# A change to a kernel

A Trainium2 kernel in Tile. Each change is traced through the code before it is run; then its result is given, and at the end why.

## The inputs

From the reference program:

~~~python
D_MODEL = 2048
BATCH = 1
SEQ = 256
DEPTH = 1
CONV_WIDTH = D_MODEL // 2
CONV_K = 3
HEAD_DIM = 128
ATTN_WIDTH = D_MODEL // 2
N_HEADS = ATTN_WIDTH // HEAD_DIM
D_FF = 4 * D_MODEL
BLOCK_Q = 128
EPS = 1e-6
SPLIT_SIZES = (CONV_WIDTH, CONV_WIDTH, CONV_WIDTH,
               ATTN_WIDTH, ATTN_WIDTH, ATTN_WIDTH,
               N_HEADS, D_MODEL, D_MODEL)
IN_COLS = sum(SPLIT_SIZES)
SPLIT_POINTS = tuple(int(v) for v in np.cumsum(SPLIT_SIZES)[:-1])
ATTN_WIDTH_2 = D_MODEL // 2
ATTN_HEAD_DIM = 128
N_ATTN_HEADS = ATTN_WIDTH_2 // ATTN_HEAD_DIM
SSM_WIDTH = D_MODEL - ATTN_WIDTH_2
SSM_HEAD_DIM = 64
N_SSM_HEADS = SSM_WIDTH // SSM_HEAD_DIM
N_SSM_GROUPS = 2
SSM_HEADS_PER_GROUP = N_SSM_HEADS // N_SSM_GROUPS
D_STATE = 128
SSM_CONV = 4
SSM_CHUNK = 256
SSM_CONV_CH = SSM_WIDTH + 2 * N_SSM_GROUPS * D_STATE
MOBA_BLOCK = 256
MOBA_TOPK = 3
MOBA_Q_CHUNK = 32
REL_BUCKETS = 32
REL_MAX_DIST = 128
FFN_DIM = 5632
FFN_CONV = 3
_drawn_inputs = setup_inputs
def setup_inputs(seed=0):
    out = dict(first_inputs(seed))
    for name, value in second_inputs(seed + 1).items():
        if name != "x":
            out[name + "_2"] = value
    return out
def setup_inputs(seed=0):
    import zlib
    import numpy as np
    out = dict(_drawn_inputs(seed))
    spreads = {}
    factors = {'g_mix': 2.786,
     'b_gate': 8.0,
     'g_mlp': 3.231,
     'g_final': 2.797,
     'b_ada_2': 3.964,
     'norm_mix_g_2': 3.108,
     'rel_bias_2': 3.818,
     'attn_norm_g_2': 5.19,
     'conv_ssm_b_2': 32.357,
     'd_skip_2': 196.433,
     'ssm_norm_g_2': 5.956,
     'norm_ffn_g_2': 3.938,
     'conv_ffn_b_2': 21.662}
    for name, (base, spread) in spreads.items():
        noise = np.random.default_rng([zlib.crc32(name.encode()), seed]).standard_normal(out[name].shape)
        drawn = base * np.exp(spread * noise) if base else spread * noise
        out[name] = __import__('jax').numpy.asarray(drawn.astype(out[name].dtype))
    for name, factor in factors.items():
        out[name] = (out[name] * factor).astype(out[name].dtype)
    return out
~~~

## The kernel

This version passes the check below. Parts that the changes do not touch are left out, as marked.

~~~python
from contextlib import ExitStack
import concourse.bass as bass
import concourse.tile as tile
from concourse import mybir
from concourse._compat import with_exitstack
F32 = mybir.dt.float32
FR = mybir.dt.float32r
AF = mybir.ActivationFunctionType
OP = mybir.AluOpType
AX = mybir.AxisListType
P = 128
S = 256
D = 2048
KT = D // P
EPS = 1e-6
NEG = -1.0e30
SCALE = 128.0 ** -0.5
N_FF = 16
N_UP = 22
VEC = {}
_o = 0
for _n, _w in (("b_gate", 32), ("conv_w", 24), ("g_mlp", 16), ("b_ada", 96),
# ... lines 23 to 26 left out
    _o += _w
NVEC = _o
@with_exitstack
def body(ctx: ExitStack, tc: tile.TileContext, x_d, xT_d, vec_d, con_d, rel_d, relc_d, gfin_d, c_d, fg_d,
         wf_d, wdt_d, win_d, wv_d, wco_d, wao_d, wmix_d, wff1_d, wff2_d, wada_d, win2_d, wv2_d, wout_d, wup_d,
         wdn_d, rscr, xscr, out):
    nc = tc.nc
    V, A, T, G = nc.vector, nc.scalar, nc.tensor, nc.gpsimd
    cp = ctx.enter_context(tc.tile_pool(name="cp", bufs=1))
    wp = ctx.enter_context(tc.tile_pool(name="wp", bufs=3))
    sb = ctx.enter_context(tc.tile_pool(name="sb", bufs=1))
    tp = ctx.enter_context(tc.tile_pool(name="tp", bufs=2))
    acc = ctx.enter_context(tc.tile_pool(name="acc", bufs=2, space=bass.MemoryType.PSUM))
    smp = ctx.enter_context(tc.tile_pool(name="smp", bufs=4, space=bass.MemoryType.PSUM))
    def bank(name):
        return smp.tile([P, 512], F32, tag="sm", name=name)
    def q4(shape, name, dt=F32):
        return sb.tile(shape, dt, tag="q4", bufs=7, name=name)
    def a16(name, dt=FR):
        return sb.tile([P, 8, 2, S], dt, tag="a16", bufs=1, name=name)
    def r8(name, shape=(P, D)):
        return sb.tile(list(shape), F32, tag="r8", bufs=2, name=name)
    def load(dst, src):
        tc.keep_in_program_order(nc.sync.dma_start(dst, src))
    def act_chunk(name, i):
        hl = sb.tile([P, 4, 2, S], FR, tag="act", bufs=4, name=f"{name}A{i}")
        return hl[:, :, 0, :], hl[:, :, 1, :], hl
    xv = x_d.rearrange("(t p) d -> p t d", p=P)
    xTg = sb.tile([P, 16 + KT * S], F32, tag="xs", name="xT")
    xT = xTg[:, 16:].rearrange("p (k s) -> p k s", k=KT)
    vec = cp.tile([P, NVEC], F32, name="vec")
    con = cp.tile([P, 1152], F32, name="con")
    ident = con[:, 0:128]
    c_bc = r8("c_bc")
    utri = con[:, 128:256]
    gmask = con[:, 128:512]
    ones = con[:, 384:512]
    slow = con[:, 512:640]
    cmask = con[:, 640:1024]
    flip = con[:, 1024:1152]
    def vc(name, i):
        return vec[:, VEC[name] + i:VEC[name] + i + 1]
    mhalf = cp.tile([P, 2], F32, name="mhalf")
    V.memset(mhalf, -0.5)
    warm = cp.tile([P, 2], F32, name="warm")
    A.activation(warm, mhalf, AF.Square)
    n_ada = [0]
    n_pc = [0]
    mod = cp.tile([P, 96], F32, name="mod")
    def ada():
        i = n_ada[0]
        n_ada[0] += 1
        w = wp.tile([P, D], F32, tag="wraw", name=f"wada{i}")
        load(w, wada_d[i])
        V.scalar_tensor_tensor(w, w, 1.0, c_bc, op0=OP.mult, op1=OP.mult,
                               accum_out=mod[:, i:i + 1])
    def piece(src, parts=1, feed=None, extra=None, nt=4, hold=None):
        n_pc[0] += 1
        if n_ada[0] < 96 and n_pc[0] > 18 and n_ada[0] < (n_pc[0] - 18) * 0.47:
            ada()
        raw = wp.tile([P, 2048], F32, tag="wraw", name=f"wraw{n_pc[0]}")
        if extra is None:
            h = wp.tile([P, 2048], FR, tag="wH", name=f"wH{n_pc[0]}")
            l = wp.tile([P, 2048], FR, tag="wL", name=f"wL{n_pc[0]}")
        else:
            hl = a16(f"wHL{n_pc[0]}").rearrange("p k b s -> p (k b s)")
            h, l = hl[:, 0:2048], hl[:, 2048:4096]
        if feed is None:
            load(raw, src)
        else:
            for i in range(4):
                feed(i)
                load(raw[:, i * 512:(i + 1) * 512], src[:, i * 512:(i + 1) * 512])
        w = 2048 // parts
        for i in range(parts):
            sl = slice(i * w, (i + 1) * w)
            A.activation(h[:, sl], raw[:, sl], AF.Copy)
            ins = V.tensor_tensor(l[:, sl], raw[:, sl], h[:, sl].bitcast(F32), op=OP.subtract)
            if hold is not None and i == 0:
                behind(ins, hold)
        return h.rearrange("p (k n) -> p k n", k=nt), l.rearrange("p (k n) -> p k n", k=nt)
    def mm(o, l, r, first, last):
        return T.matmul(o, l, r, start=first, stop=last, skip_group_check=True)
    def behind(ins, prev):
        tc.add_manual_dep(ins.ins, prev.ins.name,
                          mybir.DependencyInfo(mybir.DependencyClass.NoSync, mybir.DependencyReason.DATA),
                          reason="behind")
    last_mm = [None]
    def bblock(W, nb, acts, name, dst, post=None, pre=None, nk=None, parts=1, feed=None, scale=None,
               mid=None):
        nk = nk or len(acts) // 8
        for hf in range(2):
            ps = acc.tile([P, 2, 512], F32, tag="acc", name=f"{name}_{hf}")
            for kg in range(nk):
                if pre is not None and hf == 0:
                    pre(kg)
                fd = feed if hf == 0 and kg == 0 else None
                h, l = piece(W[2 * nb + hf, kg], parts if hf == 0 or kg == nk - 1 else 1, fd, nt=8)
                last = kg == nk - 1
                xs = acts[8 * kg:8 * kg + 8]
                def hi(k, n):
                    mm(ps[:, n, :], h[:, k, n * P:(n + 1) * P], xs[k][2], kg == 0 and k == 0, False)
                def lo(k, n):
                    last_mm[0] = mm(ps[:, n, S:2 * S], l[:, k, n * P:(n + 1) * P], xs[k][0], False, last and k == 7)
                for ns in ((0,), (1,)) if last else (range(2),):
                    for f in (hi, lo):
                        for k in range(8):
                            for n in ns:
                                f(k, n)
            evict([ps[:, :, :]], dst, hf, scale, post)
            if mid is not None and hf == 0:
                mid()
        return dst
    def evict(banks, dst, hf, scale=None, post=None):
        t = tp.tile([P, 2, S], F32, tag="t2k", bufs=4, name="lo")
        o = dst[:, 2 * hf:2 * hf + 2, :]
        w = 2 // len(banks)
        kw = {} if scale is None else {"scale": scale}
        with tc.high_priority():
            for i, ps in enumerate(banks):
                sl = slice(i * w, (i + 1) * w)
                A.activation(t[:, sl, :], ps[:, :, S:2 * S], AF.Copy, **kw)
                if scale is None:
                    V.tensor_tensor(o[:, sl, :], ps[:, :, 0:S], t[:, sl, :], op=OP.add)
                else:
                    V.scalar_tensor_tensor(o[:, sl, :], ps[:, :, 0:S], scale, t[:, sl, :],
                                           op0=OP.mult, op1=OP.add)
        if post is not None:
            post(hf, o)
    def wide(W, halves, acts, name, dst, post=None, feed=None, lo_first=False,
             hold=None):
        ps = []
        for i, _ in enumerate(halves):
            if i < 2:
                p = acc.tile([P, 2, 512], F32, tag="acc", name=f"{name}_{i}")
                ps.append([p[:, :, :]])
            else:
                ps.append([bank(f"{name}_{i}{n}")[:, None, :] for n in range(2)])
        def col(i, n):
            return ps[i][0][:, n, :] if len(ps[i]) == 1 else ps[i][n][:, 0, :]
        for kg in range(2):
            def run(i, h, l, lo, ns):
                for k in range(8):
                    x = acts[8 * kg + k]
                    for n in ns:
                        o = col(i, n)
                        st = kg == 0 and k == 0
                        if lo:
                            mm(o[:, S:2 * S], l[:, k, n * P:(n + 1) * P], x[0], st and lo_first,
                               kg == 1 and k == 7)
                        else:
                            mm(o, h[:, k, n * P:(n + 1) * P], x[2], st and not lo_first, False)
            if kg == 0 and lo_first:
                ws = [piece(W[hf, kg], 4, nt=8, hold=hold[0] if hold and i else None)
                      for i, hf in enumerate(halves)]
                for lo in (True, False):
                    for i, (h, l) in enumerate(ws):
                        run(i, h, l, lo, range(2))
                continue
            for i, hf in enumerate(halves):
                h, l = piece(W[hf, kg], 4 if i < 2 else 1,
                             (lambda q: feed(4 * kg + q)) if feed and i == 0 else None, nt=8,
                             hold=hold[1] if hold and kg == 1 and i == 0 else None)
                for ns in (range(2),) if kg == 0 else ((0,), (1,)):
                    for lo in (False, True):
                        run(i, h, l, lo, ns)
                if kg == 1:
                    evict(ps[i], *dst(i), post=post)
    def ablock(W, nb, kgs, acts, name, small=False, parts=1):
        if small:
            ps = [bank(f"{name}_{t}") for t in range(2)]
        else:
            pt = acc.tile([P, 2, 512], F32, tag="acc", name=name)
            ps = [pt[:, t, :] for t in range(2)]
        for i, kg in enumerate(kgs):
            h, l = piece(W[nb, kg], parts)
            last = i == len(kgs) - 1
            xs = acts[4 * i:4 * i + 4]
            def hi(k, t):
                ts = slice(t * P, (t + 1) * P)
                mm(ps[t], xs[k][0][:, ts], h[:, k, :], i == 0 and k == 0, False)
                mm(ps[t], xs[k][1][:, ts], h[:, k, :], False, False)
            def lo(k, t):
                mm(ps[t], xs[k][0][:, t * P:(t + 1) * P], l[:, k, :], False, last and k == 3)
            for tt in ((0,), (1,)) if last else ((0, 1),):
                for f in (hi, lo):
                    for k in range(4):
                        for t in tt:
                            f(k, t)
        return ps
    def small_proj(w_d, n, acts, name):
        raw = tp.tile([P, KT, n], F32, tag="t1k", bufs=6, name=name + "r")
        load(raw, w_d)
        hl = tp.tile([P, KT, 2, n], FR, tag="t2k", bufs=4, name=name + "hl")
        split(hl[:, :, 0, :], hl[:, :, 1, :], raw)
        ps = bank(name + "c")
        for k in range(KT):
            mm(ps[0:2 * n, :], hl[:, k].rearrange("p a n -> p (a n)"), acts[k][2], k == 0, k == KT - 1)
        c = tp.tile([P, 2, S], F32, tag="t2k", bufs=4, name=name + "s")
        A.activation(c[0:2 * n].rearrange("p a s -> p (a s)"), ps[0:2 * n, :], AF.Copy)
# ... lines 227 to 235 left out
    def pow_rstd(dst, ms_src, inv_n):
        V.tensor_scalar(dst, ms_src, inv_n, EPS, op0=OP.mult, op1=OP.add)
        w = dst.shape[-1]
        G.tensor_tensor(dst, dst, mhalf[:, :w], op=OP.pow)
    def bcast_tok(r, name, square_too=False):
        ps = bank(name + "p")
        for t in range(2):
            T.transpose(ps[:, t * P:(t + 1) * P], r[:, t:t + 1].to_broadcast([P, P]), ident)
        bc = tp.tile([P, S], F32, tag="rbc", bufs=4, name=name)
        A.activation(bc, ps[:, :S], AF.Copy)
        return bc
    def bcast_cols(cols, name):
        o = r8(name)
        for b in range(4):
            ps = bank(f"{name}p{b}")
            for k in range(4):
                i = 4 * b + k
                T.transpose(ps[:, k * P:(k + 1) * P], cols[:, i:i + 1].to_broadcast([P, P]), ident)
            A.activation(o[:, b * 512:(b + 1) * 512], ps, AF.Copy)
        return o
    def two(bc):
        return bc[:, None, :].to_broadcast([P, 2, S])
    def junk():
        return tp.tile([P, 512], F32, tag="junk", bufs=1, name="junk")
    def split(h, l, src):
        A.activation(h, src, AF.Copy)
        V.tensor_tensor(l, src, h.bitcast(F32), op=OP.subtract)
    def t_chunk(src, i, gname, acts):
        h, l, hl = act_chunk(gname, i)
        for b in range(2):
            ps = bank(f"tr{gname}{i}{b}")
# ... lines 267 to 278 left out
    def ss_chunk(src, ssq, t, n):
        A.activation(junk(), src, AF.Square, accum_out=ssq[:, t, n:n + 1])
    held = {}
    def norm2(src, r, av, bv, name):
        acts = []
        for i in range(4):
            h, l, hl = act_chunk(name, i)
            xs = []
            for t in range(2):
                xc = tp.tile([P, 512], F32, tag="t2k", bufs=4, name="xc")
                if t == 0 and i > 0:
                    A.activation(xc, src[i][:, t, :], AF.Copy, scale=r[:, t:t + 1])
                else:
                    held[name] = V.tensor_scalar(xc, src[i][:, t, :], r[:, t:t + 1], None,
                                                 op0=OP.mult)
                    if i == 0:
                        held[name + "0"] = held[name]
                xs.append(xc)
            for b in range(2):
                ps = bank(f"tr{name}{i}{b}")
                for t in range(2):
                    for k in range(2):
                        kk = 2 * b + k
                        T.transpose(ps[:, k * S + t * P:k * S + (t + 1) * P],
                                    xs[t][:, kk * P:(kk + 1) * P], ident)
                for k in range(2):
                    kk = 2 * b + k
                    kt = 4 * i + kk
                    tt = tp.tile([P, S], F32, tag="t1k", bufs=6, name="nt")
# ... lines 308 to 322 left out
    def log1p_exp_neg_abs(xt, n, name):
        e = cp.tile([P, n], F32, name=name + "e")
        V.scalar_tensor_tensor(e, xt, -1.0, xt, op0=OP.mult, op1=OP.max)
        A.activation(e, e, AF.Exp, scale=-1.0)
        s = cp.tile([P, n], F32, name=name + "s")
# ... lines 328 to 330 left out
        z = cp.tile([P, n], F32, name=name + "z")
        V.tensor_tensor(z, s, s, op=OP.mult)
        p = cp.tile([P, n], F32, name=name + "p")
# ... lines 334 to 339 left out
    def probs(h, qT, kT, hl, bias):
        if bias is None:
# ... lines 342 to 345 left out
            kb = tp.tile([P, 384], F32, tag="t15", bufs=5, name="kb")
# ... lines 347 to 352 left out
        s = tp.tile([P, 384], F32, tag="t15", bufs=5, name="s_sb")
# ... lines 354 to 361 left out
        st = tp.tile([P, 6], F32, tag="st", bufs=4, name="st")
        for i, sl in enumerate((slice(0, P), slice(P, 3 * P))):
            V.tensor_reduce(st[:, i:i + 1], s[:, sl], axis=AX.X, op=OP.max, negate=True)
            A.activation(s[:, sl], s[:, sl], AF.Exp, bias=st[:, i:i + 1],
                         accum_out=st[:, 2 + i:3 + i])
        V.reciprocal(st[:, 4:6], st[:, 2:4])
        for i, sl in enumerate((slice(0, P), slice(P, 3 * P))):
            V.tensor_scalar(s[:, sl], s[:, sl], st[:, 4 + i:5 + i], None, op0=OP.mult)
        return s
    def weigh(h, s, vt, hl):
        pp = bank(f"pt{h}")
        for i in range(3):
            T.transpose(pp[:, i * P:(i + 1) * P], s[:, i * P:(i + 1) * P], ident)
        pT = tp.tile([P, 384], F32, tag="t15", bufs=5, name="pT")
        A.activation(pT, pp[:, 0:384], AF.Copy)
        o = bank(f"o{h}")
        mm(o[:, 0:S], vt[:, 0, hl * P:(hl + 1) * P], pT[:, 0:S], True, False)
        mm(o[:, P:S], vt[:, 1, hl * P:(hl + 1) * P], pT[:, S:384], False, True)
        return o[:, 0:S]
    def heads(j, qT, kT, vt, bias, put):
        s = {0: probs(4 * j, qT, kT, 0, bias)}
        for hl in range(4):
            if hl < 3:
                s[hl + 1] = probs(4 * j + hl + 1, qT, kT, hl + 1, bias)
            put(4 * j + hl, weigh(4 * j + hl, s.pop(hl), vt, hl))
    h1 = []
    h1_last = [None]
    sq0 = []
    def h1_tiles(h, l, hl, k0, k1):
        c0, c1 = (16 if k0 else 0) + k0 * S, 16 + k1 * S
        if k0 < 4:
            A.dma_start(xTg[:, c0:c1], xT_d[:, c0:c1])
        else:
            load(xTg[:, c0:c1], xT_d[:, c0:c1])
        for kt in range(k0, k1):
            k = kt % 4
            h1_last[0] = A.activation(h[:, k, :], xT[:, kt, :], AF.Copy, scale=xTg[:, kt:kt + 1])
            V.scalar_tensor_tensor(l[:, k, :], xT[:, kt, :], xTg[:, kt:kt + 1],
                                   h[:, k, :].bitcast(F32), op0=OP.mult, op1=OP.subtract)
            h1.append((h[:, k, :], l[:, k, :], hl[:, k]))
    ccs = q4([P, 4, S], "ccs0")
    cvs = q4([P, 4, S], "cvs0")
    chunks = [act_chunk("h1", i) for i in range(4)]
    wide(win_d, (4, 5, 8, 9), h1, "cc0", lambda i: ((ccs, cvs)[i // 2], i % 2),
         feed=lambda q: h1_tiles(*chunks[q // 2], 2 * q, 2 * q + 2))
    load(vec, vec_d)
    load(con, con_d)
    with tc.high_priority():
        sacc = junk().rearrange("p (a s) -> p a s", a=2)
        for i in range(8):
            if i == 0:
                behind(A.activation(sacc, xT[:, 0:2, :], AF.Square), h1_last[0])
            else:
                sq = tp.tile([P, 2, S], F32, tag="t2k", bufs=4, name="sq0")
                behind(A.activation(sq, xT[:, 2 * i:2 * i + 2, :], AF.Square), h1_last[0])
                V.tensor_tensor(sacc, sacc, sq, op=OP.add)
    ps = bank("rs0p")
    for t in range(2):
        for b in range(2):
            mm(ps[:, t:t + 1], sacc[:, b, t * P:(t + 1) * P], ones[:, 0:1], t == 0 and b == 0, b == 1)
    rs0 = cp.tile([P, 2], F32, name="rs0")
    pow_rstd(rs0, ps[:, 0:2], 1.0 / D)
    rbc = bcast_tok(rs0, "rbc0")
    rbc2 = tp.tile([P, S], F32, tag="rbc2", bufs=1, name="rbc2")
    V.tensor_tensor(rbc2, rbc, rbc, op=OP.mult)
    cyc = a16("cyc")
    cyh, cyl = cyc[:, :, 0, :], cyc[:, :, 1, :]
    for j in range(2):
        if j:
            ccs = bblock(win_d, 3, h1, "cc1", q4([P, 4, S], "ccs1"))
            load(c_bc, c_d.partition_broadcast(P))
            A.activation(c_bc, c_bc, AF.Silu)
            cvs = bblock(win_d, 5, h1, "cv1", q4([P, 4, S], "cvs1"))
        for b in range(2):
            sl = slice(2 * b, 2 * b + 2)
            V.tensor_tensor(ccs[:, sl, :], ccs[:, sl, :], two(rbc2), op=OP.mult)
            V.tensor_tensor(ccs[:, sl, :], cvs[:, sl, :], ccs[:, sl, :], op=OP.mult)
        y = q4([P, 4, S], f"y{j}")
        for k in range(4):
            ch = 4 * j + k
            A.activation(y[:, k, :], ccs[:, k, :], AF.Copy, scale=vc("conv_w", 16 + ch))
            for tap in (1, 2):
                V.scalar_tensor_tensor(y[:, k, tap:], ccs[:, k, :S - tap],
                                       vc("conv_w", (2 - tap) * 8 + ch), y[:, k, tap:],
                                       op0=OP.mult, op1=OP.add)
        V.tensor_tensor(y, y, rbc[:, None, :].to_broadcast([P, 4, S]), op=OP.mult)
        def cb_done(hf, o):
            sl = slice(4 * j + 2 * hf, 4 * j + 2 * hf + 2)
            yy = y[:, 2 * hf:2 * hf + 2, :]
            V.tensor_tensor(yy, o, yy, op=OP.mult)
            split(cyh[:, sl, :], cyl[:, sl, :], yy)
        bblock(win_d, 0 + j, h1, f"cb{j}", q4([P, 4, S], f"cbs{j}"), cb_done)
    cy = [(cyh[:, k, :], cyl[:, k, :], cyc[:, k]) for k in range(8)]
    def gate(nb, off, name):
        def done(hf, o):
            V.tensor_tensor(o, o, two(rbc), op=OP.mult)
            for k in range(2):
                A.activation(o[:, k, :], o[:, k, :], AF.Sigmoid, bias=vc("b_gate", off + 2 * hf + k))
        return bblock(win_d, nb, h1, name, q4([P, 4, S], name + "s"), done)
    fps = small_proj(wf_d, 8, h1, "wf")
    fx = cp.tile([P, 16], F32, name="fx")
    bf = vec[:, VEC["b_f"]:VEC["b_f"] + 8]
    for t in range(2):
        V.scalar_tensor_tensor(fx[:, 8 * t:8 * t + 8], fps[:, 8 * t:8 * t + 8], rs0[:, t:t + 1], bf,
                               op0=OP.mult, op1=OP.add)
    flp = log1p_exp_neg_abs(fx, 16, "f")
    ea = cp.tile([P, 16], F32, name="ea")
    tc.keep_in_program_order(
        A.activation(ea, vec[:, VEC["a_log"]:VEC["a_log"] + 16], AF.Exp))
    V.scalar_tensor_tensor(flp, fx, 0.0, flp, op0=OP.min, op1=OP.subtract)
    cps = bank("cps")
# ... lines 473 to 475 left out
    cum = cp.tile([P, 16], F32, name="cum")
    A.activation(cum, cps[:, 0:16], AF.Copy)
    merged = sb.tile([P, KT, S], F32, tag="xs", name="merged")
    for j in range(4):
        g = gate(10 + j, 4 * j, f"gc{j}")
        def co_done(hf, o):
            V.tensor_tensor(merged[:, 4 * j + 2 * hf:4 * j + 2 * hf + 2, :], o,
                            g[:, 2 * hf:2 * hf + 2, :], op=OP.mult)
        bblock(wco_d, j, cy, f"co{j}", q4([P, 4, S], f"cos{j}"), co_done)
    atc = a16("atc")
    ath, atl = atc[:, :, 0, :], atc[:, :, 1, :]
    for j in range(2):
        qT = bblock(win_d, 6 + j, h1, f"q{j}", q4([P, 4, S], f"qT{j}"),
                    lambda hf, o: V.scalar_tensor_tensor(o, o, SCALE, two(rbc),
                                                         op0=OP.mult, op1=OP.mult))
        kT = bblock(win_d, 8 + j, h1, f"k{j}", q4([P, 4, S], f"kT{j}"),
                    lambda hf, o: V.tensor_tensor(o, o, two(rbc), op=OP.mult))
        ps = ablock(wv_d, j, range(4), h1, f"v{j}")
        vt = q4([P, 2, 512], f"vt{j}")
        for t in range(2):
# ... lines 496 to 501 left out
    def attn_out(j):
        g = gas.pop(j)
        def done(hf, o):
            sl = slice(4 * j + 2 * hf, 4 * j + 2 * hf + 2)
            gb = g[:, 2 * hf:2 * hf + 2, :]
            V.tensor_tensor(gb, o, gb, op=OP.mult)
            V.tensor_tensor(merged[:, sl, :], merged[:, sl, :], gb, op=OP.add)
        bblock(wao_d, j, at, f"ao{j}", q4([P, 4, S], f"aos{j}"), done)
# ... lines 510 to 517 left out
    for j in range(4):
        h, l, hl = act_chunk("mg", j)
        for b in range(2):
            split(h[:, 2 * b:2 * b + 2, :], l[:, 2 * b:2 * b + 2, :],
                  merged[:, 4 * j + 2 * b:4 * j + 2 * b + 2, :])
        mg.extend((h[:, k, :], l[:, k, :], hl[:, k]) for k in range(4))
    x1 = sb.tile([P, 2, D], F32, tag="xs", name="x1")
    ss1 = cp.tile([P, 2, 4], F32, name="ss1")
# ... lines 526 to 530 left out
        ps = ablock(wmix_d, n, range(4), mg, f"mix{n}")
# ... lines 532 to 535 left out
    rs1 = cp.tile([P, 2], F32, name="rs1")
    V.tensor_reduce(rs1, ss1, axis=AX.X, op=OP.add)
    pow_rstd(rs1, rs1, 1.0 / D)
    rbm = bcast_tok(rs1, "rbm")
    rel = cp.tile([32, 8], F32, name="rel")
    load(rel, rel_d)
    relc = [tp.tile([32, 384], F32, tag="t15", bufs=5, name=f"relc{i}") for i in range(2)]
    for i in range(2):
        load(relc[i], relc_d[:, 384 * i:384 * i + 384])
    gf_bc = r8("gf_bc")
    load(gf_bc, gfin_d.partition_broadcast(P))
    ssa = cp.tile([P, 2, 4], F32, name="ssa")
    ssb = cp.tile([P, 2, 4], F32, name="ssb")
# ... lines 549 to 552 left out
        def done(hf, r):
            sl = slice(2 * hf, 2 * hf + 2)
            V.scalar_tensor_tensor(r, r, 0.0, two(rbm), op0=OP.max, op1=OP.mult)
            A.activation(r, r, AF.Square)
            split(uh[:, sl, :], ul[:, sl, :], r)
# ... lines 558 to 564 left out
    def ff2(c, u, upto=4):
        for n in range(upto):
            cs = slice(n * 512, (n + 1) * 512)
            ps = ablock(wff2_d, n, (2 * c, 2 * c + 1), u, f"ff2_{c}_{n}", True)
            if c == N_FF // 2 - 1:
                x1_last(n, ps)
                continue
            for t in range(2):
                V.tensor_tensor(x1[:, t, cs], ps[t], x1[:, t, cs], op=OP.add)
    def x1_last(n, ps):
        cs = slice(n * 512, (n + 1) * 512)
        xg, xs = (x1, cs) if n < 3 else (q4([P, 2, 512], "xg3"), slice(0, 512))
        for t in range(2):
            V.tensor_tensor(x1[:, t, cs], ps[t], x1[:, t, cs], op=OP.add)
            ss_chunk(x1[:, t, cs], ssa, t, n)
            V.tensor_tensor(xg[:, t, xs], x1[:, t, cs], gf_bc[:, cs], op=OP.mult)
            if n < 3:
                ss_chunk(xg[:, t, xs], ssb, t, n)
            else:
                sqx = tp.tile([P, 512], F32, tag="t2k", bufs=4, name="sqx")
                V.scalar_tensor_tensor(sqx, xg[:, t, xs], 1.0, xg[:, t, xs], op0=OP.mult,
                                       op1=OP.mult, accum_out=ssb[:, t, n:n + 1])
        A.dma_start(xsv[:, :, cs], xg[:, :, xs])
        xgs.append(xg[:, :, xs])
    def rel_tiles():
        fls = []
        for b in range(2):
            fl = q4([P, 4, S], f"fl{b}")
            A.dma_start(fl, bass.AP(tensor=rscr.tensor, offset=rscr.offset + 4 * b * 384,
                                    ap=[[1, P], [384, 4], [1, S]]))
            fls.append(fl)
        return fls
# ... lines 597 to 599 left out
    rsb = tp.tile([8, 384], F32, tag="t15", bufs=5, name="rsb")
# ... lines 601 to 603 left out
    for c in range(N_FF // 2):
        if c == N_FF // 2 - 1:
            while n_ada[0] < 96:
                ada()
            V.tensor_tensor(mod, mod, vec[:, VEC["b_ada"]:VEC["b_ada"] + 96], op=OP.add)
            am = cp.tile([P, 16], F32, name="am")
            V.scalar_tensor_tensor(am, mod[:, 16:32], 1.0, vec[:, VEC["norm_mix_g"]:VEC["norm_mix_g"] + 16],
                                   op0=OP.add, op1=OP.mult)
            af = cp.tile([P, 16], F32, name="af")
            V.scalar_tensor_tensor(af, mod[:, 64:80], 1.0, vec[:, VEC["norm_ffn_g"]:VEC["norm_ffn_g"] + 16],
                                   op0=OP.add, op1=OP.mult)
            fls = rel_tiles()
            toep = r8("toep", (P, 8, S))
            for b in range(2):
                for k in range(2):
# ... lines 619 to 628 left out
    ra = cp.tile([P, 2], F32, name="ra")
    rb = cp.tile([P, 2], F32, name="rb")
    re = cp.tile([P, 2], F32, name="re")
    with tc.high_priority():
        x1_last(3, ps3)
        for t in range(2):
            tc_ = slice(t, t + 1)
            V.tensor_reduce(ra[:, tc_], ssa[:, t, :], axis=AX.X, op=OP.add)
            V.tensor_scalar(re[:, tc_], ra[:, tc_], EPS / D, EPS * EPS, op0=OP.mult, op1=OP.add)
            V.tensor_reduce(rb[:, tc_], ssb[:, t, :], axis=AX.X, op=OP.add)
            V.scalar_tensor_tensor(rb[:, tc_], rb[:, tc_], 1.0 / D, re[:, tc_], op0=OP.mult, op1=OP.add)
            G.tensor_tensor(rb[:, tc_], rb[:, tc_], mhalf[:, 0:1], op=OP.pow)
        h3 = norm2(xgs, rb, am, mod[:, 0:16], "h3")
    pow_rstd(ra, ra, 1.0 / D)
    def conv4(nb, ch0, name, first=False):
# ... lines 644 to 662 left out
    dtx = cp.tile([P, 32], F32, name="dtx")
    for t in range(2):
        V.tensor_tensor(dtx[:, 16 * t:16 * t + 16], dps[:, 16 * t:16 * t + 16],
                        vec[:, VEC["dt_bias"]:VEC["dt_bias"] + 16], op=OP.add)
    dt = log1p_exp_neg_abs(dtx, 32, "dt")
    V.scalar_tensor_tensor(dt, dtx, 0.0, dt, op0=OP.max, op1=OP.add)
    adt = cp.tile([P, 32], F32, name="adt")
# ... lines 670 to 672 left out
    slow_r = cp.tile([P, P], FR, name="slow_r")
# ... lines 674 to 677 left out
    pre = cp.tile([P, 32], F32, name="pre")
    A.activation(pre, pps[:, 0:32], AF.Copy)
    gm = cp.tile([P, 2, 384], F32, name="gm")
# ... lines 681 to 686 left out
    cat = sb.tile([P, KT, S], F32, tag="xs", name="cat")
    xx = a16("xx", F32).rearrange("p k b s -> p (k b s)")
    xhT = xx[:, 0:2048].rearrange("p (k s) -> p k s", k=8)
    Xt = xx[:, 2048:4096].rearrange("p (t c) -> p t c", t=2)
    def ssm_x(j):
        y = conv4(4 + j, 4 * j, f"xsc{j}")
        A.activation(xhT[:, 4 * j:4 * j + 4, :], y, AF.Silu)
        for t in range(2):
            xp = bank(f"xp{j}{t}")
            for k in range(4):
                T.transpose(xp[:, k * P:(k + 1) * P], xhT[:, 4 * j + k, t * P:(t + 1) * P], ident)
            o = 16 * t + 8 * j
            V.tensor_tensor(Xt[:, t, 512 * j:512 * j + 512].rearrange("p (h d) -> p h d", h=8),
                            xp.rearrange("p (h d) -> p h d", h=8),
                            dt[:, o:o + 8, None].to_broadcast([P, 8, 64]), op=OP.mult)
    def ssm_prep(j, hq):
        h0 = 8 * j + 4 * hq
        lah = q4([P, 2, 4, P], f"lah{h0}", FR)
        lal = q4([P, 2, 4, P], f"lal{h0}", FR)
        for t in range(2):
            for r in range(4):
                a = adt[:, 16 * t + h0 + r:16 * t + h0 + r + 1]
                V.tensor_scalar(lah[:, t, r, :], utri, a, None, op0=OP.mult)
                V.scalar_tensor_tensor(lal[:, t, r, :], utri, a, lah[:, t, r, :].bitcast(F32),
                                       op0=OP.mult, op1=OP.subtract)
        return lah, lal
    def ssm_decay(j, hq, lah, lal):
        h0 = 8 * j + 4 * hq
        m = []
        for t in range(3):
            ps = bank(f"d{h0}{t}")
            mt = tp.tile([P, 4, P], F32, tag="t2k", bufs=4, name=f"m{t}")
            if t < 2:
                mm(ps, slow_r, lah[:, t].rearrange("p h l -> p (h l)"), True, False)
                mm(ps, slow_r, lal[:, t].rearrange("p h l -> p (h l)"), False, True)
                A.activation(mt.rearrange("p h l -> p (h l)"), ps, AF.Exp)
            else:
                for r in range(4):
                    T.transpose(ps[:, r * P:(r + 1) * P],
                                pre[:, 16 + h0 + r:17 + h0 + r].to_broadcast([P, P]), ident)
                for r in range(4):
                    A.activation(mt[:, r, :], ps[:, r * P:(r + 1) * P], AF.Exp,
                                 bias=pre[:, h0 + r:h0 + r + 1])
            V.tensor_tensor(mt, mt, gm[:, j, t * P:(t + 1) * P][:, None, :].to_broadcast([P, 4, P]),
                            op=OP.mult)
            m.append(mt)
        return m
    def ssm_out(j, hq, m, prev):
        h0 = 8 * j + 4 * hq
        for pr in range(2):
            yp = bank(f"yp{h0}{pr}")
            for r in range(2):
                hl = 2 * pr + r
                xc = slice((h0 + hl) * 64, (h0 + hl) * 64 + 64)
                o = yp[64 * r:64 * r + 64, :]
                first = mm(o[:, 0:P], Xt[:, 0, xc], m[0][:, hl, :], True, True)
                if pr == 0 and r == 0:
                    behind(first, prev)
                mm(o[:, P:S], Xt[:, 0, xc], m[2][:, hl, :], False, False)
                mm(o[:, P:S], Xt[:, 1, xc], m[1][:, hl, :], False, True)
            kt = 4 * j + 2 * hq + pr
            V.scalar_tensor_tensor(cat[:, 8 + kt, :], xhT[:, kt, :], vc("d_skip", kt), yp[:, 0:S],
                                   op0=OP.mult, op1=OP.add)
    def rms_ch(k0, nk, inv_n, name):
        sacc = tp.tile([P, S], F32, tag="t1k", bufs=6, name=name + "a")
        for i in range(nk):
            if i == 0:
                A.activation(sacc, cat[:, k0, :], AF.Square)
            else:
                sq = tp.tile([P, S], F32, tag="t1k", bufs=6, name="sq")
                A.activation(sq, cat[:, k0 + i, :], AF.Square)
                V.tensor_tensor(sacc, sacc, sq, op=OP.add)
        ps = bank(name + "p")
        for t in range(2):
            mm(ps[:, t:t + 1], sacc[:, t * P:(t + 1) * P], ones[:, 0:1], t == 0, True)
        r = cp.tile([P, 2], F32, name=name + "r")
        pow_rstd(r, ps[:, 0:2], inv_n)
        return bcast_tok(r, name + "b")
    def cat_split(i, r, gname, off, acts):
        h, l, hl = act_chunk("cat", i)
        for k in range(4):
            kt = 4 * i + k
            V.scalar_tensor_tensor(cat[:, kt, :], cat[:, kt, :], vc(gname, kt - off), r,
                                   op0=OP.mult, op1=OP.mult)
        for b in range(2):
            split(h[:, 2 * b:2 * b + 2, :], l[:, 2 * b:2 * b + 2, :],
                  cat[:, 4 * i + 2 * b:4 * i + 2 * b + 2, :])
        acts.extend((h[:, k, :], l[:, k, :], hl[:, k]) for k in range(4))
    ssm_x(0)
    ssm_x(1)
    qk = []
    for j in range(2):
        for hq, (nb, nm, sc) in enumerate(((0 + j, f"q2{j}", SCALE), (2 + j, f"k2{j}", None))):
            la = ssm_prep(j, hq)
            ms = []
            qk.append(bblock(win2_d, nb, h3, nm, q4([P, 4, S], nm + "T"), scale=sc,
                             mid=lambda: ms.extend(ssm_decay(j, hq, *la))))
            ssm_out(j, hq, ms, last_mm[0])
    for j in range(2):
        ps = ablock(wv2_d, j, range(4), h3, f"v2{j}")
        vt = q4([P, 2, 512], f"vt2{j}")
        for t in range(2):
            A.activation(vt[:, t, :], ps[t], AF.Copy)
        heads(j, qk[2 * j], qk[2 * j + 1], vt, toep, lambda h, o: V.tensor_copy(cat[:, h, :], o))
    ratt = rms_ch(0, 8, 1.0 / 1024, "ratt")
    gm_bc = bcast_cols(mod[:, 32:48], "gm_bc")
    gf2 = bcast_cols(mod[:, 80:96], "gf2")
    rss = []
    for j in range(2):
        z = bblock(win2_d, 6 + j, h3, f"z{j}", q4([P, 4, S], f"zs{j}"),
                   lambda hf, o: A.activation(o, o, AF.Silu))
        sl = slice(8 + 4 * j, 12 + 4 * j)
        V.tensor_tensor(cat[:, sl, :], cat[:, sl, :], z, op=OP.mult)
        if j == 0:
            rss.append(rms_ch(8, 4, 1.0 / 512, "rss0"))
    ca = []
    cat_split(0, ratt, "attn_norm_g", 0, ca)
    cat_split(1, ratt, "attn_norm_g", 0, ca)
    cat_split(2, rss[0], "ssm_norm_g", 8, ca)
    cat_split(3, rms_ch(12, 4, 1.0 / 512, "rss1"), "ssm_norm_g", 8, ca)
    x3 = sb.tile([P, 2, D], F32, tag="xs", name="x3")
    ss3 = cp.tile([P, 2, 4], F32, name="ss3")
    rs3 = cp.tile([P, 2], F32, name="rs3")
    def wo_out(n, t, ps, xr):
        cs = slice(n * 512, (n + 1) * 512)
        tm = tp.tile([P, 512], F32, tag="t2k", bufs=4, name="tm")
        V.tensor_tensor(tm, ps, gm_bc[:, cs], op=OP.mult)
        V.scalar_tensor_tensor(x3[:, t, cs], xr[:, t, :], ra[:, t:t + 1], tm,
                               op0=OP.mult, op1=OP.add)
        ss_chunk(x3[:, t, cs], ss3, t, n)
    xrs = [q4([P, 2, 512], f"x2r{n}") for n in range(4)]
    for n in range(4):
        A.dma_start(xrs[n], xsv[:, :, n * 512:(n + 1) * 512])
    for n in range(4):
        ps = ablock(wout_d, n, range(4), ca, f"wo{n}", n == 3)
        if n < 3:
            for t in range(2):
                wo_out(n, t, ps[t], xrs[n])
    with tc.high_priority():
        for t in range(2):
            wo_out(3, t, ps[t], xrs[3])
            V.tensor_reduce(rs3[:, t:t + 1], ss3[:, t, :], axis=AX.X, op=OP.add)
            pow_rstd(rs3[:, t:t + 1], rs3[:, t:t + 1], 1.0 / D)
        h4 = norm2([x3[:, :, i * 512:(i + 1) * 512] for i in range(4)], rs3, af, mod[:, 48:64], "h4")
    fg = r8("fg")
    def up(j):
        raw = q4([P, 4, S], f"up{j}r")
# ... lines 834 to 853 left out
    def down(c, u):
        for n in range(4):
            cs = slice(n * 512, (n + 1) * 512)
            ps = ablock(wdn_d, n, (c,), u, f"dn{c}_{n}", True, 4 if c == N_UP // 2 - 2 else 1)
            for t in range(2):
                tm = tp.tile([P, 512], F32, tag="t2k", bufs=4, name="tm")
                V.tensor_tensor(tm, ps[t], gf2[:, cs], op=OP.mult)
                V.tensor_tensor(x3[:, t, cs], x3[:, t, cs], tm, op=OP.add)
    def down_last(c, u):
        ws = [piece(wdn_d[n, c], 4, extra=None if n < 3 else True) for n in range(4)]
        rs4 = cp.tile([P, 2], F32, name="rs4")
        ss4 = cp.tile([P, 2, 5], F32, name="ss4")
        V.memset(ss4, 0.0)
        for t in range(2):
            ts = slice(t * P, (t + 1) * P)
            for n in range(4):
# ... lines 870 to 872 left out
                for j, (a, b) in enumerate(cuts):
                    for k in range(4):
                        mm(ps[:, a:b], u[k][0][:, ts], h[:, k, a:b], k == 0 and j == 0, False)
                        mm(ps[:, a:b], u[k][1][:, ts], h[:, k, a:b], False, False)
                    for k in range(4):
                        mm(ps[:, a:b], u[k][0][:, ts], l[:, k, a:b], False, k == 3)
                    cs = slice(n * 512 + a, n * 512 + b)
                    tm = tp.tile([P, 512], F32, tag="t2k", bufs=4, name="tm")
                    V.tensor_tensor(tm[:, a:b], ps[:, a:b], gf2[:, cs], op=OP.mult)
                    V.tensor_tensor(x3[:, t, cs], x3[:, t, cs], tm[:, a:b], op=OP.add)
                    A.activation(junk()[:, a:b], x3[:, t, cs], AF.Square, accum_out=ss4[:, t, n + j:n + j + 1])
                    if t and n == 3:
                        y3 = tp.tile([P, 512], F32, tag="t2k", bufs=4, name="y3") if j == 0 else y3
# ... lines 886 to 888 left out
            r = rs4[:, t:t + 1]
            V.tensor_reduce(r, ss4[:, t, :], axis=AX.X, op=OP.add)
            pow_rstd(r, r, 1.0 / D)
            for n in range(4):
                cs = slice(n * 512, (n + 1) * 512)
                src = y3 if t and n == 3 else x3[:, t, cs]
                if n in (1, 3):
                    V.tensor_scalar(x3[:, t, cs], src, r, None, op0=OP.mult)
# ... lines 897 to 912 left out
def kernel(**inputs):
# ... lines 914 to 917 left out
    def pack(w):
        k, n = w.shape
        w = w.reshape(k // 512, 4, P, n // 512, 512).transpose(3, 0, 2, 1, 4)
        return np.ascontiguousarray(w).reshape(n // 512, k // 512, P, 2048)
    def pack2(w):
        k, n = w.shape
        w = w.reshape(k // 1024, 8, P, n // 256, 256).transpose(3, 0, 2, 1, 4)
        return np.ascontiguousarray(w).reshape(n // 256, k // 1024, P, 2048)
    def packs(w):
        k, n = w.shape
        return np.ascontiguousarray(w.reshape(KT, P, n).transpose(1, 0, 2))
    def cols(a):
        return a.reshape(-1, P).T
    def rows(a):
        return np.broadcast_to(a.reshape(1, -1), (P, a.size))
    vec = {
        "b_gate": cols(i["b_gate"]), "conv_w": cols(i["conv_w"]),
        "g_mlp": cols(i["g_mlp"]), "b_ada": cols(i["b_ada_2"]),
        "norm_mix_g": cols(i["norm_mix_g_2"]), "attn_norm_g": cols(i["attn_norm_g_2"]),
        "conv_ssm_w": cols(i["conv_ssm_w_2"]), "conv_ssm_b": cols(i["conv_ssm_b_2"]),
        "d_skip": cols(np.repeat(i["d_skip_2"].reshape(-1), 64)),
        "ssm_norm_g": cols(i["ssm_norm_g_2"]), "norm_ffn_g": cols(i["norm_ffn_g_2"]),
        "conv_ffn_w": cols(i["conv_ffn_w_2"]), "conv_ffn_b": cols(i["conv_ffn_b_2"]),
        "dt_bias": rows(i["dt_bias_2"]), "b_f": rows(i["b_f"]), "a_log": rows(i["a_log_2"]),
    }
    f32 = np.float32
    ar = np.arange(P)
    up = (ar[:, None] <= ar[None, :]).astype(f32)
    con = np.zeros((P, 1152), f32)
    con[:, 0:128] = np.eye(P, dtype=f32)
    con[:, 128:256] = up
    con[:, 256:384] = up
    con[:, 384:512] = 1.0
    con[:, 512:640] = (ar[:, None] > ar[None, :]).astype(f32)
    cm = np.where(ar[None, :] <= ar[:, None], f32(0.0), f32(NEG))
    con[:, 640:768] = cm
    con[:, 896:1024] = cm
    con[:, 1024:1152] = np.eye(P, dtype=f32)[::-1]
    dist = 255 - np.arange(384)
    n_ = np.maximum(dist, 0)
    nf = np.maximum(n_, 16).astype(f32)
    large = 16 + (np.log(nf / f32(16)) / f32(np.log(8.0)) * f32(16)).astype(np.int32)
    bucket = np.where(n_ < 16, n_, np.minimum(large, 31))
    relc = np.zeros((32, 768), f32)
    relc[bucket, np.arange(384)] = 1.0
    relc[0:8, 384:] = np.where(dist >= 0, f32(0.0), f32(NEG))[None, :]
    w = i["w_in"][0]
    w2 = i["w_in_2"][0]
    wu = i["w_up_2"][0].reshape(D, 2, N_UP, 256).transpose(0, 2, 1, 3).reshape(D, 2 * 5632)
    arrays = {
        "x": np.ascontiguousarray(i["x"][0]),
        "xT": np.ascontiguousarray(np.concatenate(
            [cols(i["g_mix"]), i["x"][0].T.reshape(KT, P, S).transpose(1, 0, 2).reshape(P, KT * S)], axis=1)),
        "vec": np.ascontiguousarray(np.concatenate([vec[k] for k in VEC], axis=1)),
        "con": con,
        "rel": np.ascontiguousarray(i["rel_bias_2"]),
        "relc": relc,
        "gfin": np.ascontiguousarray(i["g_final"]),
        "c": np.ascontiguousarray(i["c_2"].reshape(-1)),
        "fg": np.ascontiguousarray(i["final_norm_g_2"]),
        "wf": packs(w[:, 6144:6152]),
        "wdt": packs(w2[:, 5632:5648]),
        "win": pack2(np.concatenate([w[:, :5120], w[:, 6152:]], axis=1)),
        "wv": pack(w[:, 5120:6144]),
        "wco": pack2(i["w_conv_out"][0]),
        "wao": pack2(i["w_attn_out"][0]),
        "wmix": pack(i["w_mix_out"][0]),
        "wff1": pack2(i["w_ff1"][0]),
        "wff2": pack(i["w_ff2"][0]),
        "wada": np.ascontiguousarray(i["w_ada_2"][0].reshape(D, 96, P).transpose(1, 2, 0)),
        "win2": pack2(np.concatenate([w2[:, :2048], w2[:, 3072:5632]], axis=1)),
        "wv2": pack(w2[:, 2048:3072]),
        "wout": pack(i["w_out_2"][0]),
        "wup": pack2(wu),
        "wdn": pack(i["w_down_2"][0]),
    }
    nc = bacc.Bacc("TRN2", target_bir_lowering=False, num_devices=1,
                   dynamic_dma_scratch_size=1024)
    feed, args = {}, []
    for name, a in arrays.items():
        feed["in_" + name] = a
        args.append(nc.dram_tensor("in_" + name, a.shape, F32, kind="ExternalInput").ap())
    args.append(nc.dram_tensor("rel_scratch", (8, 384), F32, kind="Internal").ap())
    args.append(nc.dram_tensor("x_scratch", (S, D), F32, kind="Internal").ap())
    args.append(nc.dram_tensor("out_0_dram", (1, S, D), F32, kind="ExternalOutput").ap())
# ... lines 1003 to 1007 left out
~~~

## The check

Each version is built for the chip and then run in the instruction-level simulator with its race detector on. The run must end, and the outputs must be finite and agree with the reference within bounds. A version can fail by a data race, a semaphore race, a deadlock, NaN or inf, wrong values, a read of memory that it has not written, or a refusal by the build. The simulator fills memory that was never written with NaN and refuses most reads of bytes that still belong to an earlier tile. Tile gives a tile its slot at its first write; tiles of one tag take their slots in the order in which the code first writes them, while other ready work may be reordered; a deadlock over slots is found when the kernel is built.

## Change 1, to the kernel above

~~~diff
--- before.py
+++ after.py
@@ -52,12 +52,16 @@
         hl = sb.tile([P, 4, 2, S], FR, tag="act", bufs=4, name=f"{name}A{i}")
         return hl[:, :, 0, :], hl[:, :, 1, :], hl
     xv = x_d.rearrange("(t p) d -> p t d", p=P)
-    xTg = sb.tile([P, 16 + KT * S], F32, tag="xs", name="xT")
-    xT = xTg[:, 16:].rearrange("p (k s) -> p k s", k=KT)
-    vec = cp.tile([P, NVEC], F32, name="vec")
+    c_bc = r8("c_bc")
+    ccs = q4([P, 4, S], "ccs0")
+    cvs = q4([P, 4, S], "cvs0")
+    chunks = [act_chunk("h1", i) for i in range(4)]
+    cyc = a16("cyc")
+    xTg = sb.tile([P, 32 + KT * S], F32, tag="xs", name="xT")
+    xT = xTg[:, 32:].rearrange("p (k s) -> p k s", k=KT)
+    vec = cp.tile([P, NVEC + 16], F32, name="vec")[:, 0:NVEC]
     con = cp.tile([P, 1152], F32, name="con")
     ident = con[:, 0:128]
-    c_bc = r8("c_bc")
     utri = con[:, 128:256]
     gmask = con[:, 128:512]
     ones = con[:, 384:512]
@@ -112,6 +116,7 @@
                           mybir.DependencyInfo(mybir.DependencyClass.NoSync, mybir.DependencyReason.DATA),
                           reason="behind")
     last_mm = [None]
+    flip_lo = [False]
     def bblock(W, nb, acts, name, dst, post=None, pre=None, nk=None, parts=1, feed=None, scale=None,
                mid=None):
         nk = nk or len(acts) // 8
@@ -124,15 +129,20 @@
                 h, l = piece(W[2 * nb + hf, kg], parts if hf == 0 or kg == nk - 1 else 1, fd, nt=8)
                 last = kg == nk - 1
                 xs = acts[8 * kg:8 * kg + 8]
+                lead = [None]
                 def hi(k, n):
-                    mm(ps[:, n, :], h[:, k, n * P:(n + 1) * P], xs[k][2], kg == 0 and k == 0, False)
+                    last_mm[0] = mm(ps[:, n, :], h[:, k, n * P:(n + 1) * P], xs[k][2],
+                                    kg == 0 and k == 0 and not lead[0], last and k == 7)
                 def lo(k, n):
-                    last_mm[0] = mm(ps[:, n, S:2 * S], l[:, k, n * P:(n + 1) * P], xs[k][0], False, last and k == 7)
+                    last_mm[0] = mm(ps[:, n, S:2 * S], l[:, k, n * P:(n + 1) * P], xs[k][0],
+                                    kg == 0 and k == 0 and lead[0], last and k == 7)
                 for ns in ((0,), (1,)) if last else (range(2),):
-                    for f in (hi, lo):
+                    lead[0] = flip_lo[0]
+                    for f in (lo, hi) if lead[0] else (hi, lo):
                         for k in range(8):
                             for n in ns:
                                 f(k, n)
+                    flip_lo[0] = not flip_lo[0]
             evict([ps[:, :, :]], dst, hf, scale, post)
             if mid is not None and hf == 0:
                 mid()
@@ -388,7 +398,7 @@
     h1_last = [None]
     sq0 = []
     def h1_tiles(h, l, hl, k0, k1):
-        c0, c1 = (16 if k0 else 0) + k0 * S, 16 + k1 * S
+        c0, c1 = (32 if k0 else 0) + k0 * S, 32 + k1 * S
         if k0 < 4:
             A.dma_start(xTg[:, c0:c1], xT_d[:, c0:c1])
         else:
@@ -399,9 +409,6 @@
             V.scalar_tensor_tensor(l[:, k, :], xT[:, kt, :], xTg[:, kt:kt + 1],
                                    h[:, k, :].bitcast(F32), op0=OP.mult, op1=OP.subtract)
             h1.append((h[:, k, :], l[:, k, :], hl[:, k]))
-    ccs = q4([P, 4, S], "ccs0")
-    cvs = q4([P, 4, S], "cvs0")
-    chunks = [act_chunk("h1", i) for i in range(4)]
     wide(win_d, (4, 5, 8, 9), h1, "cc0", lambda i: ((ccs, cvs)[i // 2], i % 2),
          feed=lambda q: h1_tiles(*chunks[q // 2], 2 * q, 2 * q + 2))
     load(vec, vec_d)
@@ -424,7 +431,6 @@
     rbc = bcast_tok(rs0, "rbc0")
     rbc2 = tp.tile([P, S], F32, tag="rbc2", bufs=1, name="rbc2")
     V.tensor_tensor(rbc2, rbc, rbc, op=OP.mult)
-    cyc = a16("cyc")
     cyh, cyl = cyc[:, :, 0, :], cyc[:, :, 1, :]
     for j in range(2):
         if j:
@@ -782,23 +788,24 @@
             qk.append(bblock(win2_d, nb, h3, nm, q4([P, 4, S], nm + "T"), scale=sc,
                              mid=lambda: ms.extend(ssm_decay(j, hq, *la))))
             ssm_out(j, hq, ms, last_mm[0])
+    gm_bc = None
+    rss = []
     for j in range(2):
         ps = ablock(wv2_d, j, range(4), h3, f"v2{j}")
         vt = q4([P, 2, 512], f"vt2{j}")
         for t in range(2):
             A.activation(vt[:, t, :], ps[t], AF.Copy)
         heads(j, qk[2 * j], qk[2 * j + 1], vt, toep, lambda h, o: V.tensor_copy(cat[:, h, :], o))
-    ratt = rms_ch(0, 8, 1.0 / 1024, "ratt")
-    gm_bc = bcast_cols(mod[:, 32:48], "gm_bc")
-    gf2 = bcast_cols(mod[:, 80:96], "gf2")
-    rss = []
-    for j in range(2):
+        if j:
+            ratt = rms_ch(0, 8, 1.0 / 1024, "ratt")
         z = bblock(win2_d, 6 + j, h3, f"z{j}", q4([P, 4, S], f"zs{j}"),
                    lambda hf, o: A.activation(o, o, AF.Silu))
         sl = slice(8 + 4 * j, 12 + 4 * j)
         V.tensor_tensor(cat[:, sl, :], cat[:, sl, :], z, op=OP.mult)
         if j == 0:
             rss.append(rms_ch(8, 4, 1.0 / 512, "rss0"))
+            gm_bc = bcast_cols(mod[:, 32:48], "gm_bc")
+    gf2 = bcast_cols(mod[:, 80:96], "gf2")
     ca = []
     cat_split(0, ratt, "attn_norm_g", 0, ca)
     cat_split(1, ratt, "attn_norm_g", 0, ca)
@@ -967,7 +974,7 @@
     arrays = {
         "x": np.ascontiguousarray(i["x"][0]),
         "xT": np.ascontiguousarray(np.concatenate(
-            [cols(i["g_mix"]), i["x"][0].T.reshape(KT, P, S).transpose(1, 0, 2).reshape(P, KT * S)], axis=1)),
+            [cols(i["g_mix"]), cols(i["g_mix"]), i["x"][0].T.reshape(KT, P, S).transpose(1, 0, 2).reshape(P, KT * S)], axis=1)),
         "vec": np.ascontiguousarray(np.concatenate([vec[k] for k in VEC], axis=1)),
         "con": con,
         "rel": np.ascontiguousarray(i["rel_bias_2"]),
~~~

### Trace

1. The hunks in diff order.
   - Setup: `c_bc`, `ccs`, `cvs`, `chunks` and `cyc` get their `tile()` calls early (tags r8, q4, act, a16). `xTg` grows from 16+4096 to 32+4096 columns. `vec` becomes a slice of an NVEC+16 tile.
   - `flip_lo` is a new toggle. `bblock` now orders hi/lo by `lead[0]`, with changed start and stop flags on both acc banks, and `last_mm` is set by both functions.
   - `h1_tiles` uses 32 in place of 16. The old `tile()` calls for `ccs`, `cvs`, `chunks` and `cyc` are removed.
   - Tail of the attention part: z0 follows heads 0, z1 follows heads 1. `ratt` sits in trip j=1, `gm_bc` is built in trip j=0, and `gf2` comes after the loop. The tags involved include q4, r8, rbc, acc, sm and t1k.
   - Host: `cols(g_mix)` appears twice in `xT`.

2. Early `tile()` calls. `r8`, `q4`, `a16` and `act_chunk` are all defined above `xv`, so every name exists. A slot is taken at first write. `cyc` is first written by `split(cyh...)` in `cb_done` for j=0, and no other a16 tile is written before it: `atc`, `xx` and the `extra` tile of `piece` come later. `c_bc` is first written by `load(c_bc, ...)` in trip j=1, as before. The first-write order of each tag is unchanged.

3. Layout of `xT`. The host array has 16+16+4096 = 4128 columns, and `xTg` has 32+4096 = 4128.
   - First trip, k0=0, k1=2: c0=0, c1=32+512=544.
   - Next, k0=2: c0=32+512=544, c1=32+1024=1056.
   - Middle, k0=8: c0=2080, c1=2592.
   - Last, k0=14: c0=3616, c1=4128.

   There is no gap or overlap, and the end equals the width. The scale operand `xTg[:, kt:kt + 1]`, kt 0..15, reads the first copy of g_mix, which is loaded in the first piece. `xT = xTg[:, 32:]` starts at x. The values match on both sides, so this closes.

4. `vec`. The slice has NVEC columns, the same as `vec_d`. `vc` and the direct slices index below NVEC, so the 16 spare columns are never read. Growth is 64 bytes here and 64 in the xs slot, small enough to skip the sum.

5. Start flags in `bblock`. Could a leading lo leave the bank in a wrong state? Bank n is `ps[:, n, :]`, 512 fp32, one whole 2 KiB bank. Take kg=0, nk=2, lead True, ns=range(2).
   - lo(0,0) writes columns 256:512 of bank 0 with start True. lo(0,1) does so on bank 1.
   - lo(1..7) add.
   - hi(0,0) has start `True and True and not True` = False and writes columns 0:512. Columns 0:256 have clear bits, so they are overwritten. Columns 256:512 have set bits, so they are added to.

   The Trainium skill's PSUM page says that `first_mm` clears the bits of the whole bank over the written quadrants, and that a later matmul overwrites where the bit is clear and adds where it is set. All 128 partitions are output, so all four quadrants are cleared. The sums are those of the old order, rounded in another order.

6. Lead False: hi(0,n) starts over 0:512 and lo adds with start False. This is the old behaviour.

7. Does a flip between kg=0 and kg=1 restart a bank? With kg=1, `kg == 0` is False in both functions, so no start is set, whatever the lead. For the last kg, ns=(0,) runs with one lead and ns=(1,) with the other, both adding. If a call has nk=1, kg=0 is also the last: bank 0 starts under its own lead, and bank 1 under the toggled lead. `lead[0]` is assigned before each group's calls, so each bank gets exactly one start matmul and it is the first one on that bank.

8. Is the closure stale? `hi` and `lo` are called inside the same kg trip that made `lead = [None]`, after it is set. The flag expressions give booleans in every case.

9. Stop flags. Now both hi(7,n) and lo(7,n) on the last kg carry stop, so the first of them stops before eight more matmuls follow. The PSUM page says `last_mm` has no observable effect, and `mm` passes `skip_group_check=True`. `rms_ch` already writes a second matmul without start after one with stop in the same bank. `evict` reads the whole tile, so it depends on every matmul of either kind.

10. `last_mm`. Old code kept the last lo. Now it keeps the last matmul of either kind, which in program order is the last of the block. `behind(first, prev)` in `ssm_out` points to an earlier TensorE instruction, so no cycle arises. The first matmul of `ssm_out` neither feeds nor precedes that block.

11. Weights. With lo leading, l is needed first. `l` comes from `raw` minus `h`, and those dependencies are tracked. wH and wL tiles are still first written in the order of `piece`, so the order of reads does not alter slot order.

12. r8, two slots, order c_bc, gf_bc, toep, gm_bc, gf2, fg. Does the early `gm_bc` clash with `toep`, still read by heads of j=1? `toep` took the slot of c_bc, whose last reader was the last `ada()`. `gm_bc` takes that of `gf_bc`, last read in `x1_last(3, ps3)`, earlier in the code. Then `gf2` is written after the loop, when heads(1) has read `toep` for the last time, and takes its slot. Had `gf2` been moved inside trip j=0, it would have had to wait for a later reader; it was not. `fg` follows `gm_bc`, whose readers in `wo_out` precede it.

13. q4, seven slots. Live after the qk loop: q20, k20, q21, k21. Trip 0 adds vt20 (5) and z0 (6). heads(0) has ended the use of q20, k20 and vt20 before z0 is first written, in program order. Trip 1 adds vt21 and z1. The live count never exceeds seven, and no first write needs a slot freed only by a later instruction. Then four `x2r` tiles follow once these are gone.

14. `cat`. z0 multiplies cat 8..11, already written by `ssm_out` for j=0. heads(1) writes cat 4..7, disjoint from those. `rms_ch(8, 4)` reads 8..11 after the multiplication. `ratt` reads 0..7 after both heads calls. z1 multiplies 12..15, and rss1 reads them inside the last `cat_split`. All `h3` reads by v21 and z1 precede the first `act_chunk("cat", 0)` write.

15. rbc, four slots: rbc0, rbm, then rss0, ratt, rss1. Only three of these are live at the end, so the swapped order is harmless. The banks of `bcast_cols` in trip 0 are each released by their own Copy. `mod` was complete before h3.

16. Names. `ratt` is assigned at j=1 and read after the loop. `gm_bc = None` is replaced in trip 0 before `wo_out` reads it. `rss` is defined before the loop. The left-out callers of `bblock` (ff1, conv4, up) may pass nk or pre in unseen ways; step 7 covers any nk.

17. Weighing. No step ended in a fault. The riskiest new access is the non-starting `hi` at k=0 onto columns 0:256, which relies on lo's start clearing the whole bank; `kg == 0 and k == 0 and lead[0]` on the first lo closes it. The next is `gm_bc` beside `toep`, closed by the last read of `gf_bc` in `x1_last`. The forecast is that the version should pass.

Verdict before the run: it passes the check (chance of passing: 91 in 100).

### Result

The version passed the check. It also gave the right result on a Trainium2 chip.

## Why change 1 passed

A near version read memory that it had not written, or went out of bounds:

~~~text
RuntimeError: Attempt to read data for psum tensor co0_0_1468 (id: 22) accessed memory that's potentially conflicting with
  - gc0_0_1295 (line 120, id: 20)
~~~

From that version to this one:

~~~diff
--- before.py
+++ after.py
@@ -53,4 +53,9 @@
         return hl[:, :, 0, :], hl[:, :, 1, :], hl
     xv = x_d.rearrange("(t p) d -> p t d", p=P)
+    c_bc = r8("c_bc")
+    ccs = q4([P, 4, S], "ccs0")
+    cvs = q4([P, 4, S], "cvs0")
+    chunks = [act_chunk("h1", i) for i in range(4)]
+    cyc = a16("cyc")
     xTg = sb.tile([P, 32 + KT * S], F32, tag="xs", name="xT")
     xT = xTg[:, 32:].rearrange("p (k s) -> p k s", k=KT)
@@ -58,5 +63,4 @@
     con = cp.tile([P, 1152], F32, name="con")
     ident = con[:, 0:128]
-    c_bc = r8("c_bc")
     utri = con[:, 128:256]
     gmask = con[:, 128:512]
@@ -126,13 +130,14 @@
                 last = kg == nk - 1
                 xs = acts[8 * kg:8 * kg + 8]
-                lead = flip_lo[0]
+                lead = [None]
                 def hi(k, n):
                     last_mm[0] = mm(ps[:, n, :], h[:, k, n * P:(n + 1) * P], xs[k][2],
-                                    kg == 0 and k == 0 and not lead, last and k == 7)
+                                    kg == 0 and k == 0 and not lead[0], last and k == 7)
                 def lo(k, n):
                     last_mm[0] = mm(ps[:, n, S:2 * S], l[:, k, n * P:(n + 1) * P], xs[k][0],
-                                    kg == 0 and k == 0 and lead, last and k == 7)
+                                    kg == 0 and k == 0 and lead[0], last and k == 7)
                 for ns in ((0,), (1,)) if last else (range(2),):
-                    for f in (lo, hi) if flip_lo[0] else (hi, lo):
+                    lead[0] = flip_lo[0]
+                    for f in (lo, hi) if lead[0] else (hi, lo):
                         for k in range(8):
                             for n in ns:
@@ -405,7 +410,4 @@
                                    h[:, k, :].bitcast(F32), op0=OP.mult, op1=OP.subtract)
             h1.append((h[:, k, :], l[:, k, :], hl[:, k]))
-    ccs = q4([P, 4, S], "ccs0")
-    cvs = q4([P, 4, S], "cvs0")
-    chunks = [act_chunk("h1", i) for i in range(4)]
     wide(win_d, (4, 5, 8, 9), h1, "cc0", lambda i: ((ccs, cvs)[i // 2], i % 2),
          feed=lambda q: h1_tiles(*chunks[q // 2], 2 * q, 2 * q + 2))
@@ -430,5 +432,4 @@
     rbc2 = tp.tile([P, S], F32, tag="rbc2", bufs=1, name="rbc2")
     V.tensor_tensor(rbc2, rbc, rbc, op=OP.mult)
-    cyc = a16("cyc")
     cyh, cyl = cyc[:, :, 0, :], cyc[:, :, 1, :]
     for j in range(2):
~~~

The place easiest to break is the start flag of each `ps` bank when `bblock` has one `kg` trip. `co0` is such a call: `cy` holds 8 entries, so `nk` is 1 and `kg == 0` is also `last`. The groups `(0,)` and `(1,)` then run separately, and `flip_lo[0]` toggles between them.

The near version set `lead` once per `kg` but chose the order from `flip_lo[0]` per group. In group `(1,)` the two disagree: the function that runs first has start False, and the start arrives on the second function after eight matmuls. The first matmul on bank 1 then accumulates onto what the slot held. With `acc` at two slots and `gc0_0`, `gc0_1` allocated just before, `co0_0` reuses the slot of `gc0_0`. That is the pair in the message; the exact matmul is likely, as the message gives none.

Here `lead[0] = flip_lo[0]` stands inside the `ns` loop, and both the order and the flags read `lead[0]`. Each bank's first matmul carries start. By the Trainium skill's PSUM page that start clears the written-bits of the whole 2 KiB bank over the written quadrants, so the later 512-column `hi` overwrites columns 0:256 and adds in 256:512.

The trace in hindsight. The forecast was right. Step 7 decided it: it takes `nk=1`, lets bank 1 start under the toggled lead, and notes that `lead[0]` is assigned before each group's calls. Step 8 closes the stale-closure question, and step 5 gives the whole-bank clear. Step 17 ranks the non-starting `hi` as riskiest, while the near run failed at the place of step 7. Step 16 leaves the `nk` and `pre` of the left-out callers unseen and leans on step 7 for them. The result settles, for the check, the doubled stop flags of step 9 and the slot orders of steps 12, 13 and 15, and the chip run also gave the right result.

To carry over. When a change alternates which matmul leads an accumulation group, check that the order and the start flag read the same value at the same loop level, above all where one trip is both first and last and the toggle fires between banks.
